# A change to a kernel

A Trainium2 kernel in Tile. Each change is traced through the code before it is run; then its result is given, and at the end why.

## The inputs

From the reference program:

~~~python
D_MODEL = 1024
BATCH = 1
SEQ = 2048
DEPTH = 2
GRID_W = 64
CTX_LEN = 256
EPS = 1e-6
NEG_INF = -1e30
f32 = jnp.float32
SSD_HEADS = 16
SSD_HEAD_DIM = 64
SSD_GROUPS = 2
SSD_STATE = 128
SSD_CONV = 5
SSD_CHUNK = 128
SSD_INNER = SSD_HEADS * SSD_HEAD_DIM
SSD_BC = SSD_GROUPS * SSD_STATE
SSD_XBC = SSD_INNER + 2 * SSD_BC
ATT_HEADS = 16
ATT_KV_HEADS = 4
ATT_HEAD_DIM = 64
WINDOW = 128
ATT_BLOCK = 128
ROPE_THETA = 10000.0
ATT_Q = ATT_HEADS * ATT_HEAD_DIM
ATT_KV = 2 * ATT_KV_HEADS * ATT_HEAD_DIM
EVEN_SPLITS = [SSD_INNER,
               SSD_INNER + SSD_XBC,
               SSD_INNER + SSD_XBC + 2 * SSD_HEADS,
               SSD_INNER + SSD_XBC + 2 * SSD_HEADS + ATT_Q,
               SSD_INNER + SSD_XBC + 2 * SSD_HEADS + ATT_Q + ATT_KV]
EVEN_IN = SSD_INNER + SSD_XBC + 2 * SSD_HEADS + ATT_Q + ATT_KV + ATT_Q
EVEN_OUT = SSD_INNER + ATT_Q
S5_WIDTH = 1024
S5_GROUP_CH = 16
S5_GROUPS = S5_WIDTH // S5_GROUP_CH
S5_STATE = 64
N_ODD = DEPTH // 2
~~~

The reference program's inputs, by name, type and shape:

~~~text
x: float32 [1, 2048, 1024]
c: float32 [1, 1024]
ctx: float32 [1, 256, 1024]
c_ctx: float32 [1024]
e_norm_w: float32 [1, 1024]
e_ada_w: float32 [1, 1024, 3072]
e_ada_b: float32 [1, 3072]
e_w_in: float32 [1, 1024, 5152]
e_conv_w: float32 [1, 5, 1536]
e_conv_b: float32 [1, 1536]
e_dt_bias: float32 [1, 2, 16]
e_a_log: float32 [1, 2, 16]
e_d_skip: float32 [1, 16]
e_ssd_norm_w: float32 [1, 1024]
e_sink: float32 [1, 16]
e_w_out: float32 [1, 2048, 1024]
o_norm_w: float32 [1, 1024]
o_ada_w: float32 [1, 1024, 3072]
o_ada_b: float32 [1, 3072]
o_w_in: float32 [1, 1024, 2048]
o_lam_re: float32 [1, 2, 64, 64]
o_lam_im: float32 [1, 2, 64, 64]
o_log_step: float32 [1, 2, 64]
o_b_re: float32 [1, 64, 64, 16]
o_b_im: float32 [1, 64, 64, 16]
o_c_re: float32 [1, 64, 16, 64]
o_c_im: float32 [1, 64, 16, 64]
o_d_skip: float32 [1, 1024]
o_glu_w: float32 [1, 1024, 1024]
o_glu_b: float32 [1, 1024]
o_w_out: float32 [1, 1024, 1024]
final_norm_w: float32 [1024]
~~~

## The kernel

This version passes the check below. Parts that the changes do not touch are left out, as marked.

~~~python
import numpy as np
from contextlib import ExitStack
import concourse.bass as bass
import concourse.tile as tile
from concourse import mybir
F32 = mybir.dt.float32
F32R = mybir.dt.float32r
BF = mybir.dt.bfloat16
I32 = mybir.dt.int32
AF = mybir.ActivationFunctionType
ALU = mybir.AluOpType
AX = mybir.AxisListType
PSUM = bass.MemoryType.PSUM
# ... lines 14 to 19 stand in the diff
NT = L // P
EPS = 1e-6
NH = 16
TT = 768
NEG = -1e30
def dap(t, off, dims):
    return bass.AP(tensor=t.tensor, offset=t.offset + off, ap=[list(d) for d in dims])
class Proj:
    def __init__(self, net, w, ld, xp, wp, pp, wb=3, lead=0.1):
        self.wb, self.lead = wb, lead
        self.net, self.w_d, self.ld, self.xp, self.wp, self.pp = net, w, ld, xp, wp, pp
        self.X = {}
    def feat(self, *a, **k):
        return Feat(self, *a, **k)
    def tok(self, *a, **k):
# ... lines 35 to 41 stand in the diff
        def load():
            for ch in todo[:2]:
                if ch not in rows:
                    rows[ch] = prep(ch)
        def builds():
            while True:
# ... lines 48 to 51 left out
                ch = todo.pop(0)
# ... lines 53 to 59 stand in the diff
            while ch not in self.X:
# ... lines 61 to 67 stand in the diff
                yield blk.cost
        for n, blk in enumerate(S[:K]):
            blk.end()
            if hook:
                hook(n)
        for n, blk in enumerate(S):
# ... lines 74 to 84 left out
            last = n + 1 < len(S) and S[n + 1].chunks != blk.chunks
            for ci, ch in enumerate(blk.chunks):
                while ch not in self.X:
                    next(bg)
                for _ in blk.chunk(ci, ch):
                    next(bg)
                if last:
                    del self.X[ch]
                yield blk.cost
            blk.end()
class Feat:
    cost = 2.6
    def __init__(self, pj, col, evac, end=None, M=P, chunks=(0, 1, 2)):
# ... lines 98 to 104 stand in the diff
        for k in range(8):
            self.pj.net.mm3(ps[0:self.M], wh[:, k, :], wl[:, k, :], xh[:, k, :], xl[:, k, :], k == 0, k == 7)
            yield
        self.evac(ci, ps)
    def end(self):
# ... lines 110 to 114 left out
        pj = self.pj
# ... lines 116 to 118 left out
        xh, xl = self.pj.X[ch]
        for t in range(2):
            ps = self.pj.pp.tile([P, 256], F32, tag="mm", name="mm", bufs=2)
# ... lines 122 to 127 left out
class Net:
    def __init__(self, tc, ins, outs, dbg=None):
        self.tc, self.nc, self.i, self.o, self.dbg = tc, tc.nc, ins, outs, dbg or {}
        self.due, self.st, self.done = [], [], set()
    def scr(self, name, shape, dt=F32):
        if name in self.dbg:
            return self.dbg[name]
        return self.tc.dram_tile(shape, dt, name=name)[:]
    def pool(self, name, **kw):
        return self.tc.tile_pool(name=name, reuse_waits="tile", **kw)
    def rsqrt(self, pool, v, n, tag):
# ... lines 139 to 144 left out
        for _ in range(3):
# ... lines 146 to 148 left out
            nc.vector.tensor_tensor(y, y, t, ALU.mult)
# ... lines 150 to 162 stand in the diff
        mm = self.nc.tensor.matmul
        mm(ps, lhsT=ah, rhs=bh, start=first, stop=False)
        mm(ps, lhsT=ah, rhs=bl, start=False, stop=False)
        mm(ps, lhsT=al, rhs=bh, start=False, stop=last)
# ... lines 167 to 172 left out
            self.ident = c.tile([P, P], F32, name="ident")
# ... lines 174 to 181 left out
    def scratch(self):
# ... lines 183 to 207 left out
        self.gin_d = s("gin_d", [64, P, 512])
# ... lines 209 to 230 stand in the diff
    def modrow(self, tile_, l, m, p, c0=0, n=D):
        self.nc.sync.dma_start(tile_, dap(self.mod_d, ((0 if l == "e" else 6) + m * 3 + p) * D + c0, [[0, P], [1, n]]))
        return tile_
    def load_rows(self, x, src):
        for (r0, sr) in (src if isinstance(src, list) else [(0, src)]):
            self.nc.sync.dma_start(x[r0:r0 + sr.shape[0], :], sr)
    def row_scale(self, pool, xs, out, junk=None):
# ... lines 238 to 245 left out
    def x_load(self, pool, src):
        x = pool.tile([P, D], F32, name="xin", bufs=4)
        self.load_rows(x, src)
        return x
# ... lines 250 to 267 stand in the diff
                if j == 0:
                    yield
            nc.scalar.activation(xh[:, k:k + 2, :], xm, AF.Copy)
            self.lo(nc.vector, xl[:, k:k + 2, :], xm, xh[:, k:k + 2, :])
            yield
        out.append((xh, xl))
    def even_in(self):
        nc, i, tc = self.nc, self.i, self.tc
        with ExitStack() as st:
# ... lines 277 to 284 left out
            def xsrc(t):
                return i["ctx"][t * P:(t + 1) * P, :] if t < 2 else i["x"][(t - 2) * P:(t - 1) * P, :]
            T4 = lambda tag: sp.tile([P, D], F32, tag=tag, name=tag, bufs=2)
            rst = cp.tile([P, NT], F32, name="rst")
            x0 = []
            for t in range(6):
# ... lines 291 to 308 stand in the diff
                for kk in range(2):
                    nc.tensor.transpose(pt[:, kk, :], br[:, kk * P:(kk + 1) * P], self.ident)
                for m in range(2):
# ... lines 312 to 335 stand in the diff
                return t
# ... lines 337 to 340 left out
            tri_x = cp.tile([P, P], F32, name="trix")
# ... lines 342 to 352 stand in the diff
            scl = self.modrow(cp.tile([P, D], F32, name="scl"), "e", 0, 1)
            nwr = T4("y")
            nc.sync.dma_start(nwr, dap(i["e_norm_w"], 0, [[0, P], [1, D]]))
            nc.vector.scalar_tensor_tensor(scl, scl, 1.0, nwr, op0=ALU.add, op1=ALU.mult)
            dtb = row("dtb", i["e_dt_bias"], 32)
# ... lines 358 to 365 stand in the diff
            pj = Proj(self, w_in, 5152, xp, wp, pp)
            thr = lambda th: range(3 * th, 3 * th + 3)
            def silu_out(ps, out):
                tz = vp.tile([P, 256], F32, tag="tz", name="tz")
                nc.scalar.activation(tz, ps, AF.Tanh, scale=0.5)
                nc.vector.scalar_tensor_tensor(out, tz, 1.0, ps, op0=ALU.add, op1=ALU.mult)
            def conv_block(th, b):
# ... lines 373 to 384 left out
                def evac(ci, ps):
                    if ci == 0:
                        R = o["R"] = vp.tile([P, 904], F32, name="cR")
# ... lines 388 to 394 left out
                    nc.scalar.activation(o["R"][:, put(ci):put(ci) + 256], ps, AF.Copy)
                def conv():
                    R = o["R"]
                    if th < 2:
# ... lines 399 to 409 stand in the diff
                    nc.vector.scalar_tensor_tensor(tg[:, :n], tg[:, :n], 1.0, acc[:, :n], op0=ALU.add, op1=ALU.mult)
# ... lines 411 to 417 left out
                            ps = pp.tile([P, 4, P], F32, tag="tp", name="tp", bufs=2)
                            for q in range(m):
                                nc.tensor.transpose(ps[:, q, :], tg[:, (q0 + q) * P:(q0 + q + 1) * P], self.ident)
                            ev = vp.tile([P, 4, P], F32, tag="cE", name="cE")
# ... lines 422 to 433 left out
                            self._zt = vp.tile([P, 2, 256], F32, tag="cE", name="zt")
# ... lines 435 to 450 left out
                        self._zt = vp.tile([P, 2, 256], F32, tag="cE", name="zt")
# ... lines 452 to 460 left out
            def sequence():
# ... lines 462 to 466 left out
                return S
            def dtblk(th):
                dT = [None]
                def evac(ci, ps):
                    if ci == 0:
                        dT[0] = vp.tile([P, 896], F32, tag="cT", name="dT")[0:32, 0:TT]
                    nc.scalar.activation(dT[0][:, ci * 256:ci * 256 + 256], ps[0:32, :], AF.Copy)
                return pj.feat(2560, evac, lambda: self.after(5.0, lambda: self.dt_part(th, dT[0], dtb, ab, tri_x, ones)), M=32, chunks=thr(th))
            def hook(n):
                if n in (1, 14):
                    stats(n // 13 + 1)
            def stream1():
                yield from pj.stream(sequence(), prep, hook)
            FW = 2.0
            def stream2():
                Q = []
                for c in range(NT):
                    yield ("wait", ("xbc", 0 if c < 5 else 1 if c < 11 else 2))
                    st = {}
                    for q in range(4):
                        self.ssd_fa(c, q, st)
                        Q.append((c, q, st))
                        if len(Q) > 2:
                            self.ssd_fb(*Q.pop(0))
                        yield FW
                for x in Q:
                    self.ssd_fb(*x)
                    yield FW
                for c in (1, 0) + tuple(range(17, 1, -1)):
                    if c > 1:
                        yield ("wait", ("z", c // 6))
                    for _ in self.ssd_ba(c):
                        yield 1
                yield ("wait", ("z", 0))
                for c in (1, 0):
                    self.ssd_gt()
                    self.ssd_gate(c, None)
                    yield 2
# ... lines 505 to 511 stand in the diff
        self.due.append((self.clk + us, fn))
    def tick(self, us):
        self.clk += us
        while True:
# ... lines 516 to 520 left out
            x[1]()
# ... lines 522 to 529 stand in the diff
        while x in self.st and x[2] > 0:
            if x[3] is not None:
                if self.pe < x[3][1] if x[3][0] == "until" else x[3] not in self.done:
# ... lines 533 to 547 left out
        while x in self.st:
            x[2] = 1.0
            self.turn(x)
    def merge(self, main):
        for y in main:
# ... lines 553 to 559 stand in the diff
        while self.st:
# ... lines 561 to 564 left out
    def dt_part(self, th, dT, dtb, ab, tri_x, ones):
        nc, vp, pp = self.nc, self.vp, self.pp
        c0 = th * 6
        ps = pp.tile([P, 6, 32], F32, tag="tp", name="tp", bufs=2)
# ... lines 569 to 571 left out
        T = lambda n: vp.tile(sh, F32, name=n, bufs=1)
        dt = self.s_dt[:, c0:c0 + 6, :]
        bc = lambda r: r[:, None, :].to_broadcast(sh)
        V = nc.vector
# ... lines 576 to 579 left out
        V.tensor_scalar(s, e, 2.0, None, op0=ALU.add)
# ... lines 581 to 588 left out
        V.tensor_scalar(v, v, 0.0, None, op0=ALU.max)
        V.scalar_tensor_tensor(dt, u, 2.0, v, op0=ALU.mult, op1=ALU.add)
# ... lines 591 to 593 left out
            pf = pp.tile([P, 6, 32], F32, tag="mm", name="mm", bufs=2)
            nc.tensor.matmul(pf[:, :, 0:16], lhsT=self.maskU, rhs=v[:, :, 0:16], start=True, stop=True)
            nc.tensor.matmul(pf[:, :, 16:32], lhsT=tri_x, rhs=v[:, :, 16:32], start=True, stop=True)
            pt = pp.tile([P, 6, 32], F32, tag="tp", name="tp", bufs=2)
# ... lines 598 to 613 left out
                pr = pp.tile([P, 4, P], F32, tag="tp", name="tp", bufs=2)
# ... lines 615 to 620 left out
        nc, sp = self.nc, self.sp
        tk = slice(c * P, (c + 1) * P)
        xs = sp.tile([P, D], F32, name="xs", bufs=2)
# ... lines 624 to 630 left out
        nc, sp = self.nc, self.sp
        xw = sp.tile([P, D], F32, tag="xw", name="xw", bufs=2)
# ... lines 633 to 645 left out
        ps = self.pp.tile([P, 512], F32, tag="s3", name="st", bufs=3)
        nc.tensor.matmul(ps, lhsT=bt[:, g * P:(g + 1) * P], rhs=xw[:, gs], start=True, stop=True)
# ... lines 648 to 654 left out
        nc, pp = self.nc, self.pp
        ps = pp.tile([P, 512], F32, tag="s3", name="off", bufs=3)
        nc.tensor.matmul(ps, lhsT=ct[:, g, :], rhs=self.hst[d][:, g * 512:g * 512 + 512], start=True, stop=True)
# ... lines 658 to 661 left out
        nc, sp, pp = self.nc, self.sp, self.pp
        V, G = nc.vector, nc.gpsimd
# ... lines 664 to 677 left out
        cU, cL = st["c"]
# ... lines 679 to 681 left out
        rb = sp.tile(sh, F32, name="rb", bufs=2)
        nc.sync.dma_start(rf, dap(self.prow_d, (c * 32 + h0) * P, [[0, P], [P, 4], [1, P]]))
        nc.sync.dma_start(rb, dap(self.prow_d, (c * 32 + 16 + h0) * P, [[0, P], [P, 4], [1, P]]))
        col = lambda a, d: a[:, c, d * 16 + h0:d * 16 + h0 + 4][:, :, None].to_broadcast(sh)
# ... lines 686 to 699 left out
        nc, sp, pp = self.nc, self.sp, self.pp
        xs, ct, bt = st["l"]
# ... lines 702 to 704 left out
            st["py"] = pp.tile([P, 8, 64], F32, tag="yd", name="yd")
        py = st["py"]
# ... lines 707 to 721 left out
    def ssd_ba(self, c):
        nc, sp = self.nc, self.sp
        xs, ct, bt = self.ssd_load(c)
# ... lines 725 to 727 left out
        xw = self.ssd_xw(1, c, xs)
        h = self.ssd_decay(1, c)
        yield
        for g in range(2):
            gs = slice(g * 512, g * 512 + 512)
            if self.hst[1] is not None:
                t = sp.tile([P, 512], F32, tag="yt", name="yt", bufs=2)
                self.ssd_off(1, c, g, ct, t)
                nc.vector.tensor_tensor(y[:, gs], y[:, gs], t, ALU.add)
            self.ssd_state(1, g, h, xw, bt)
            if g == 0:
                yield
                self.ssd_gt()
        yield
        if "y_d" in self.dbg:
            nc.sync.dma_start(self.dbg["y_d"][tk, :], y)
        if c < 2:
            nc.sync.dma_start(self.yp_d[tk, :], y)
# ... lines 746 to 748 left out
    def ssd_gate(self, c, y):
        nc, sp = self.nc, self.sp
# ... lines 751 to 754 left out
        z = sp.tile([P, D], F32, tag="xw", name="z", bufs=2)
# ... lines 756 to 762 left out
        nc.scalar.activation(z, z, AF.Copy, scale=r)
        self.gz = c, z
    def ssd_gt(self):
        if self.gz is None:
            return
        nc, (c, z) = self.nc, self.gz
        self.gz = None
        for hb in range(2):
            ps = self.pp.tile([P, 4, P], F32, tag="tp", name="tp", bufs=2)
            for k in range(4):
                kk = hb * 4 + k
                nc.tensor.transpose(ps[:, k, :], z[:, kk * P:(kk + 1) * P], self.ident)
            ev = self.sp.tile([P, 4, P], F32, tag="yt", name="yev", bufs=2)
            nc.vector.tensor_tensor(ev, ps, self.nwc[:, hb * 4:hb * 4 + 4, None].to_broadcast([P, 4, P]), ALU.mult)
            nc.sync.dma_start(dap(self.ysT_d, hb * 4 * P * L + c * P, [[L, P], [P * L, 4], [1, P]]), ev)
    def attention(self):
        nc, i, tc = self.nc, self.i, self.tc
        V, G, A, T = nc.vector, nc.gpsimd, nc.scalar, nc.tensor
# ... lines 781 to 792 stand in the diff
            sink = cp.tile([P, NH], F32, name="sink")
# ... lines 794 to 819 stand in the diff
                return x
            def kprep(kt):
                x = raw(self.k_d, kt, 2, "kraw")
                s0 = slot(kt) * P
                for par in range(2):
                    src = x[par * 64:par * 64 + 64]
                    for half in range(2):
                        hs = slice(half * 64, half * 64 + 64)
                        kh = K1[hs, par::2, s0:s0 + P]
# ... lines 829 to 848 stand in the diff
                return dict(q=qprep(qt), nm=wk.tile([P, NH], F32, name="nm"), sm=wk.tile([P, NH], F32, name="sm"),
                            o=wk.tile([P, 8, P], F32, name="o"))
            def band(qt):
                if qt < 2:
# ... lines 853 to 862 left out
                ps = pp.tile([P, 1024], F32, tag="S", name="S", bufs=2)
# ... lines 864 to 894 left out
            def tr(Ps, j):
                pt = pp.tile([P, 4, P], F32, tag="pt", name="pt", bufs=2)
                for n, h4 in enumerate((0, 2, 1, 3)):
                    T.transpose(pt[:, n, :], Ps[h4][:, j * P:(j + 1) * P], self.ident)
                th = wk.tile([P, 4, P], F32R, name="th", bufs=LAG + 1 + HOLD)
                tl = wk.tile([P, 4, P], F32R, name="tl", bufs=LAG + 1 + HOLD)
                A.activation(th, pt, AF.Copy)
# ... lines 902 to 910 stand in the diff
                lo = wk.tile([64, 512], F32, name="olo", bufs=1)
                A.activation(lo, pv[64:128, :], AF.Copy)
                V.tensor_copy(hi, pv[0:64, :])
                for par in range(2):
                    cs = slice(par * 256, par * 256 + 256)
                    G.tensor_tensor(d["o"][par * 64:par * 64 + 64, 2 * hk:2 * hk + 2, :].rearrange("p a b -> p (a b)"),
                                    hi[:, cs], lo[:, cs], ALU.add)
            def finish(qt):
# ... lines 919 to 925 left out
                def rest():
                    pr = pp.tile([P, 4, P], F32, tag="pt", name="fx", bufs=2)
                    T.transpose(pr[0:NH, 0, :], r, self.ident)
# ... lines 929 to 958 stand in the diff
                        (qt, hk), Pp = prev
                        kts = band(qt) + [0, 1]
# ... lines 961 to 981 left out
            LAG, HOLD = 2, 1
            def pv_step(x):
                d, qt, hk, kt, hl, first, last = x
                if first:
                    d["pv"] = pp.tile([P, 512], F32, tag="pv", name="pv", bufs=1)
                pvm(d["pv"], kt, hk, hl, first, last)
                if last:
                    pv_out(qt, hk, d["pv"])
                    if hk == 3:
                        finish(qt)
            pieces = [("e", 2, q) for q in range(4)] + [("o", p_, q) for p_ in range(3) for q in range(4)]
            def ada_load():
                if not pieces:
# ... lines 995 to 1007 stand in the diff
                (l, p_, q), w, b, n = z
                ps = pp.tile([P, 512], F32, tag="f", name="af", bufs=1)[:, 0:64]
                self.ada(ps, lambda k: w[:, k, :])
# ... lines 1011 to 1015 left out
            def half_proj():
# ... lines 1017 to 1034 stand in the diff
                    X = xprep(0)
                    z = None
                    for t in range(NT):
                        if z:
                            ada_mm(z)
                            yield 1.5
                        z = ada_load() if t + 1 < NT else None
                        xh, xl = X
                        if t + 1 < NT:
                            X = xprep(t + 1)
                        ps = pp.tile([P, 512], F32, tag="f", name="f", bufs=1)
# ... lines 1046 to 1056 stand in the diff
        self.gen = self.add(self.s5_gen(self.right.enter_context), GEN, 18 * 10.4 + 21 + 2 * 62)
        self.merge(self.late_main())
        self.left.close()
        self.right.close()
    def late_main(self):
        self.rows = ExitStack()
# ... lines 1063 to 1065 left out
        yield from self.odd_proj()
        self.rows.close()
        yield from self.glu()
# ... lines 1069 to 1076 stand in the diff
        gate = self.modrow(ww.tile([P, D], F32, name="gate3"), "e", 1, 2)
        def xprep(t):
            x = wk.tile([P, 8, P], F32, name="x3", bufs=1)
            nc.sync.dma_start(x, dap(self.att_d, t * P, [[L, P], [P * L, 8], [1, P]]))
            xh = wk.tile([P, 8, P], F32R, name="x3h")
            xl = wk.tile([P, 8, P], F32R, name="x3l")
# ... lines 1083 to 1085 left out
        X = xprep(0)
        W = []
# ... lines 1088 to 1098 left out
        for t in range(NT):
# ... lines 1100 to 1104 left out
            if t + 1 < NT:
                X = xprep(t + 1)
# ... lines 1107 to 1129 left out
    def s5_gen(self, e):
        nc, i = self.nc, self.i
        V, G, A, T = nc.vector, nc.gpsimd, nc.scalar, nc.tensor
# ... lines 1133 to 1135 left out
        cp = e(self.pool("g_c", bufs=1, side="right"))
        wk = e(self.pool("g_w", bufs=2, side="right"))
        pp = e(self.pool("g_p", bufs=2, space=PSUM, side="right"))
        sc = [wk.tile([64, 8, P], F32, tag="O", name="g64", bufs=4) for _ in range(2)]
        lr, li, dt, ang, mag, a, b, ki, sn, cs, ar, ai, nr, den, cr, ci = [sc[n // 8][:, n % 8, :] for n in range(16)]
# ... lines 1141 to 1143 left out
        ls = cp.tile([64, 2], F32, name="ls")
# ... lines 1145 to 1189 left out
        ps = pp.tile([P, 4, 64], F32, tag="gp", name="gp")
# ... lines 1191 to 1222 left out
        C = cp.tile([P, 2, 32, 16], F32, name="C")
# ... lines 1224 to 1252 left out
        NB = 2
# ... lines 1254 to 1339 left out
    def odd_proj(self):
        nc, i = self.nc, self.i
        V, G, A, T = nc.vector, nc.gpsimd, nc.scalar, nc.tensor
        e = self.left.enter_context
        xt = e(self.pool("o1t", bufs=1))
        wp = e(self.pool("o1w", bufs=3))
        vp = e(self.pool("o1v", bufs=2))
        pp = e(self.pool("o1p", bufs=1, space=PSUM))
        xp = self.rp
        cp = e(self.pool("o1c", bufs=1))
        pj = Proj(self, i["o_w_in"], 2048, xt, wp, pp, 2, 2.0)
        rst = cp.tile([P, 16], F32, name="rst")
        scl = self.modrow(cp.tile([P, D], F32, name="scl"), "o", 0, 1)
        shr = self.modrow(cp.tile([P, D], F32, name="shr"), "o", 0, 0)
# ... lines 1354 to 1387 left out
                tz = vp.tile([P, 256], F32, name="tz")
# ... lines 1389 to 1394 left out
        S = [ublk(ch, b) for ch in parts[:3] for b in range(8)] + [gblk(ch, b) for ch in (parts[2], parts[1], parts[3]) for b in range(8)]
# ... lines 1396 to 1407 left out
    def s5_in(self, e):
        nc = self.nc
        V, G, A, T = nc.vector, nc.gpsimd, nc.scalar, nc.tensor
# ... lines 1411 to 1449 left out
    def s5_scan(self):
        V, NJ = self.nc.vector, 144
        def slots(k):
            return k, (15 - k if k < 16 else 159 - k)
        def hv(Bu, k, swap=False):
            f, b = slots(k)
            base = Bu[:, 0, 0, :, 0]
            W = NJ + 1
# ... lines 1458 to 1486 left out
    def s5_out(self, e):
        nc = self.nc
        V, G, A, T = nc.vector, nc.gpsimd, nc.scalar, nc.tensor
# ... lines 1490 to 1492 left out
        wk = e(self.pool("s5w", bufs=4, side="right"))
        pp = e(self.pool("s5q", bufs=4, space=PSUM, side="right"))
# ... lines 1495 to 1503 left out
        ld = [load(g) for g in range(3)]
# ... lines 1505 to 1511 left out
            hs = wk.tile([P, 2, P], F32, name="hs", bufs=3)
# ... lines 1513 to 1533 left out
        R = []
# ... lines 1535 to 1545 left out
        V, G, A, T = nc.vector, nc.gpsimd, nc.scalar, nc.tensor
# ... lines 1547 to 1670 left out
    cos, sin = np.cos(ang.astype(f)), np.sin(ang.astype(f))
# ... lines 1672 to 1697 left out
~~~

## The check

Each version is built for the chip and then run in the instruction-level simulator with its race detector on. The run must end, and the outputs must be finite and agree with the reference within bounds. A version can fail by a data race, a semaphore race, a deadlock, NaN or inf, wrong values, a read of memory that it has not written, or a refusal by the build. The simulator fills memory that was never written with NaN and refuses most reads of bytes that still belong to an earlier tile. Tile gives a tile its slot at its first write; tiles of one tag take their slots in the order in which the code first writes them, while other ready work may be reordered; a deadlock over slots is found when the kernel is built.

## Change 1, to the kernel above

~~~diff
--- before.py
+++ after.py
@@ -14,6 +14,9 @@
 P = 128
 D = 1024
 GEN = 217.0
+LEAD = 0.0
+CTX = 5
+SSD_END, SSD_SLOW = 30.0, 0.8
 IN_SPAN, OUT_SPAN = 40.0, 240.0
 LC, LX = 256, 2048
 L = LC + LX
@@ -35,7 +38,12 @@
         return Tok(self, *a, **k)
     def build(self, rows, ch):
         out = []
-        yield from self.net.xT_chunk(self.xp, self.pp, *rows, 3, out)
+        if callable(rows):
+            x = rows()
+            yield from self.net.xT_mod(*x)
+            out = [x[0]]
+        else:
+            yield from self.net.xT_chunk(self.xp, self.pp, *rows, 3, out)
         self.X[ch] = out[0]
     def stream(self, S, prep, hook=None):
         rows, todo, ahead = {}, list(S[0].chunks), None
@@ -53,7 +61,7 @@
                 yield from self.build(rows.pop(ch), ch)
                 load()
         bg = builds()
-        K = self.wb
+        K = self.wb + (S[0].M < P)
         for blk in S[:K]:
             blk.begin()
         for ci, ch in enumerate(S[0].chunks):
@@ -61,7 +69,7 @@
                 next(bg)
                 yield self.lead
             for n, blk in enumerate(S[:K]):
-                if ci + 1 == len(S[0].chunks) and n == 1:
+                if ci + 1 == len(S[0].chunks) and n == K - self.wb + 1:
                     S[K].begin()
                 for _ in blk.chunk(ci, ch):
                     next(bg)
@@ -98,7 +106,8 @@
         self.pj, self.col, self.evac, self.fin, self.M, self.chunks = pj, col, evac, end, M, chunks
     def begin(self):
         pj = self.pj
-        self.w = pj.net.weight(pj.wp, dap(pj.w_d, self.col, [[pj.ld, P], [P * pj.ld, 8], [1, self.M]]), [P, 8, self.M], "w", pj.wb)
+        self.w = pj.net.weight(pj.wp, dap(pj.w_d, self.col, [[pj.ld, P], [P * pj.ld, 8], [1, self.M]]), [P, 8, self.M], "w", pj.wb,
+                               to=(pj.net.vp, "tz", "tz") if self.M < P else None)
     def chunk(self, ci, ch):
         (wh, wl), (xh, xl) = self.w, self.pj.X[ch]
         ps = self.pj.pp.tile([P, 256], F32, tag="mm", name="mm", bufs=2)
@@ -150,13 +159,14 @@
         return y
     def lo(self, eng, out, x, hi):
         eng.tensor_tensor(out, x, hi.bitcast(F32), ALU.subtract)
-    def weight(self, pool, src, shape, tag, bufs, dma=None):
+    def weight(self, pool, src, shape, tag, bufs, dma=None, to=None):
         nc = self.nc
         w = pool.tile(shape, F32, tag=tag, name=tag, bufs=2)
         (dma or nc.sync).dma_start(w, src)
-        wh = pool.tile(shape, F32R, tag=tag + "h", name=tag + "h", bufs=bufs)
+        pool, th, tl = to or (pool, tag + "h", tag + "l")
+        wh = pool.tile(shape, F32R, tag=th, name=tag + "h", bufs=2 if to else bufs)
         nc.scalar.activation(wh, w, AF.Copy)
-        wl = pool.tile(shape, F32R, tag=tag + "l", name=tag + "l", bufs=bufs)
+        wl = pool.tile(shape, F32R, tag=tl, name=tag + "l", bufs=2 if to else bufs)
         self.lo(nc.gpsimd, wl, w, wh)
         return wh, wl
     def mm3(self, ps, ah, al, bh, bl, first=True, last=True):
@@ -209,22 +219,32 @@
         self.lag_d = s("lag_d", [64, 16, 496])
     def silu_c(self, c):
         nc, i = self.nc, self.i
-        cv = c.tile([P, 8, 2], F32, name="cv")
-        nc.sync.dma_start(cv[:, :, 0:1], dap(i["c"], 0, [[1, P], [P, 8], [1, 1]]))
-        nc.sync.dma_start(cv[:, :, 1:2], dap(i["c_ctx"], 0, [[1, P], [P, 8], [1, 1]]))
+        self.sv = c.tile([P, 8, 32], F32, name="cvs")
+        raw = self.sv.rearrange("p a b -> p (a b)")[0:104, 0:P]
+        r0 = 0
+        for n, m in (("e_conv_w", 60), ("e_conv_b", 12), ("e_ssd_norm_w", 8), ("e_norm_w", 8), ("c", 8), ("c_ctx", 8)):
+            nc.sync.dma_start(raw[r0:r0 + m], dap(i[n], 0, [[P, m], [1, P]]))
+            r0 += m
+        vec = c.tile([P, 104], F32, name="vecs")
+        with self.pool("condp", bufs=1, space=PSUM) as pp:
+            pt = pp.tile([P, 104], F32, name="cvp")
+            nc.tensor.transpose(pt, raw, self.ident[0:104, 0:104])
+            nc.vector.tensor_copy(vec, pt)
+        self.cw, self.cbv, self.nwc, self.nwe = vec[:, 0:60], vec[:, 60:72], vec[:, 72:80], vec[:, 80:88]
+        cv = vec[:, 88:104].rearrange("p (m k) -> p k m", m=2)
         th = c.tile([P, 8, 2], F32, name="cvt")
         nc.scalar.activation(th, cv, AF.Tanh, scale=0.5)
-        self.sv = c.tile([P, 8, 32], F32, name="cvs")
         nc.vector.memset(self.sv, 0.0)
         nc.vector.scalar_tensor_tensor(th, th, 1.0, cv, op0=ALU.add, op1=ALU.mult)
         nc.vector.tensor_scalar(self.sv[:, :, 0:2], th, 0.5, None, op0=ALU.mult)
-    def ada(self, ps, w):
+    def ada(self, ps, w, between=lambda: None):
         n = ps.shape[-1]
         for k in range(8):
             wk = w(k)
             for j in range(4):
                 self.nc.tensor.matmul(ps[32 * j:32 * j + 32, :], lhsT=self.sv[:, k, :], rhs=wk[:, j * n:(j + 1) * n],
                                       start=k == 0, stop=k == 7, tile_position=(0, 32 * j))
+            between()
     def modcol(self, tile_, l, m, p):
         self.nc.sync.dma_start(tile_, dap(self.mod_d, ((0 if l == "e" else 6) + m * 3 + p) * D, [[1, P], [P, 8]]))
         return tile_
@@ -250,18 +270,39 @@
     def x_mod(self, x, r, scale, shift, eng):
         self.nc.vector.scalar_tensor_tensor(x, x, r, scale, op0=ALU.mult, op1=ALU.mult)
         eng.tensor_tensor(x, x, shift, ALU.add)
+    def xT_tiles(self, pool, width, bufs):
+        return tuple(pool.tile([P, 8, width], F32R, name=n, bufs=bufs) for n in ("xTh", "xTl"))
+    def xT_put(self, ps, xt, k, j):
+        for t, x in enumerate(xt):
+            self.nc.tensor.transpose(ps[:, j, t * P:(t + 1) * P], x[:, (k + j) * P:(k + j + 1) * P], self.ident)
+    def xT_raw(self, pp, xt, x):
+        for k in range(0, 8, 2):
+            ps = pp.tile([P, 2, len(xt) * P], F32, tag="tp", name="tp", bufs=2)
+            for j in range(2):
+                self.xT_put(ps, xt, k, j)
+            self.nc.scalar.activation(x[1][:, k:k + 2, :].bitcast(F32), ps, AF.Copy)
+            yield
+    def xT_mod(self, x, mod):
+        nc = self.nc
+        xh, xl = x
+        for k in range(0, 8, 2):
+            xm = mod[2]()
+            for j in range(2):
+                nc.vector.tensor_scalar(xm[:, j], xl[:, k + j, :].bitcast(F32), mod[0][:, k + j:k + j + 1],
+                                        mod[1][:, k + j:k + j + 1], op0=ALU.mult, op1=ALU.add)
+            nc.scalar.activation(xh[:, k:k + 2, :], xm, AF.Copy)
+            self.lo(nc.gpsimd if k % 4 else nc.vector, xl[:, k:k + 2, :], xm, xh[:, k:k + 2, :])
+            yield
     def xT_chunk(self, pool, pp, xt, mod, bufs, out):
         nc = self.nc
         width = len(xt) * P
-        xh = pool.tile([P, 8, width], F32R, name="xTh", bufs=bufs)
-        xl = pool.tile([P, 8, width], F32R, name="xTl", bufs=bufs)
+        xh, xl = self.xT_tiles(pool, width, bufs)
         for k in range(0, 8, 2):
             ps = xm = pp.tile([P, 2, width], F32, tag="tp", name="tp", bufs=2)
             if mod:
                 xm = mod[2]()
             for j in range(2):
-                for t, x in enumerate(xt):
-                    nc.tensor.transpose(ps[:, j, t * P:(t + 1) * P], x[:, (k + j) * P:(k + j + 1) * P], self.ident)
+                self.xT_put(ps, xt, k, j)
                 if mod:
                     nc.vector.tensor_scalar(xm[:, j], ps[:, j], mod[0][:, k + j:k + j + 1], mod[1][:, k + j:k + j + 1],
                                             op0=ALU.mult, op1=ALU.add)
@@ -291,18 +332,28 @@
                 x0.append(T4("y") if t < 2 else xp.tile([P, D], F32, name="xin", bufs=4))
                 self.load_rows(x0[t], xsrc(t))
             self.row_scale(xp, x0, rst[:, 0:6], junk=lambda: vp.tile([P, 896], F32, tag="cT", name="cT", bufs=2).bitcast(BF)[:, 0:D])
+            raw = [self.xT_tiles(xp, 256, 3) for _ in range(3)]
+            def raws():
+                for ch in range(3):
+                    x = x0[2 * ch:2 * ch + 2]
+                    for t in range(2):
+                        nc.scalar.activation(x[t], x[t], AF.Copy, scale=rst[:, 2 * ch + t:2 * ch + t + 1])
+                    yield from self.xT_raw(pp, x, raw[ch])
+            rg = raws()
             mod = cp.tile([P, 2, 2, 8], F32, name="mod")
-            nw = cp.tile([P, 8], F32, name="nwe")
-            nc.sync.dma_start(nw, dap(i["e_norm_w"], 0, [[1, P], [P, 8]]))
             for p in (1, 0):
                 br = vp.tile([P, 256], F32, tag="tz", name="adab")
                 nc.sync.dma_start(br, dap(i["e_ada_b"], p * D, [[256, 4], [0, 32], [1, 256]]))
                 def wt(k):
-                    w = T4(("xs", "xw", "h")[(k + p) % 3])
+                    n = 8 * (1 - p) + k
+                    if 6 <= n < 12:
+                        w = raw[n // 2 - 3][0].bitcast(F32).rearrange("p (h k) t -> p h (k t)", h=2)[:, n % 2]
+                    else:
+                        w = T4(("xs", "xw", "h")[n % 3])
                     nc.sync.dma_start(w, i["e_ada_w"][k * P:(k + 1) * P, p * D:(p + 1) * D])
                     return w
                 ps = pp.tile([P, 512], F32, tag="s3", name="adap", bufs=3)[:, 0:256]
-                self.ada(ps, wt)
+                self.ada(ps, wt, lambda: next(rg, None))
                 nc.vector.tensor_tensor(br, ps, br, ALU.add)
                 nc.sync.dma_start(dap(self.mod_d, p * D, [[256, 4], [1, 256]]), br[0:P:32])
                 pt = pp.tile([P, 2, P], F32, tag="tp", name="tp", bufs=2)
@@ -312,24 +363,27 @@
                     o = mod[:, m, 1 - p].rearrange("p (j k) -> p j k", k=2)
                     src = pt.rearrange("p k (j c) -> p j k c", c=32)[:, :, :, m]
                     if p:
-                        nc.vector.scalar_tensor_tensor(o, src, 1.0, nw.rearrange("p (j k) -> p j k", k=2), op0=ALU.add, op1=ALU.mult)
+                        nc.vector.scalar_tensor_tensor(o, src, 1.0, self.nwe.rearrange("p (j k) -> p j k", k=2), op0=ALU.add, op1=ALU.mult)
                     else:
                         nc.vector.tensor_copy(o, src)
+            for _ in rg:
+                pass
             def stats(th):
                 self.row_scale(xp, [(lambda t=t: self.x_load(xp, xsrc(6 * th + t))) for t in range(6)], rst[:, 6 * th:6 * th + 6])
             def prep(ch):
-                x = x0[2 * ch:2 * ch + 2] if 2 * ch < len(x0) else [self.x_load(xp, xsrc(2 * ch + t)) for t in range(2)]
-                cols = ch == 0 or bool(x0)
-                if ch == 2:
-                    x0.clear()
+                m = 0 if ch else 1
+                cols = mod[:, m, 0], mod[:, m, 1], lambda: vp.tile([P, 2, 256], F32, tag="cE", name="xTm")
+                if raw:
+                    z = raw.pop(0)
+                    return lambda: (z, cols)
+                x = [self.x_load(xp, xsrc(2 * ch + t)) for t in range(2)]
                 for t in range(2):
                     r = rst[:, 2 * ch + t:2 * ch + t + 1]
-                    if cols:
+                    if ch:
+                        self.x_mod(x[t], r, scl, shr, nc.gpsimd)
+                    else:
                         nc.scalar.activation(x[t], x[t], AF.Copy, scale=r)
-                    else:
-                        self.x_mod(x[t], r, scl, shr, nc.gpsimd)
-                m = 0 if ch else 1
-                return x, (mod[:, m, 0], mod[:, m, 1], lambda: vp.tile([P, 2, 256], F32, tag="cE", name="xTm")) if cols else None
+                return x, None if ch else cols
             def row(name, src, n):
                 t = cp.tile([P, n], F32, name=name)
                 nc.sync.dma_start(t, dap(src, 0, [[0, P], [1, n]]))
@@ -342,11 +396,7 @@
             nc.sync.dma_start(tri_x, i["k_upx"])
             ones = cp.tile([P, P], F32, name="ones")
             nc.vector.memset(ones, 1.0)
-            cw = cp.tile([P, 12, 5], F32, name="cw")
-            for j in range(5):
-                nc.sync.dma_start(cw[:, :, j:j + 1], dap(i["e_conv_w"], j * 1536, [[1, P], [P, 12], [1, 1]]))
-            cbv = cp.tile([P, 12], F32, name="cbv")
-            nc.sync.dma_start(cbv, dap(i["e_conv_b"], 0, [[1, P], [P, 12]]))
+            cw, cbv = self.cw, self.cbv
             nc.vector.tensor_scalar(cw, cw, 0.5, None, op0=ALU.mult)
             nc.vector.tensor_scalar(cbv, cbv, 0.5, None, op0=ALU.mult)
             shr = self.modrow(cp.tile([P, D], F32, name="shr"), "e", 0, 0)
@@ -358,8 +408,6 @@
             ab = row("ab", i["e_a_log"], 32)
             nc.scalar.activation(ab, ab, AF.Exp)
             self.dskip = row("dskip", i["e_d_skip"], NH)
-            self.nwc = cp.tile([P, 8], F32, name="nwc")
-            nc.sync.dma_start(self.nwc, dap(i["e_ssd_norm_w"], 0, [[1, P], [P, 8]]))
             s_dt, s_nP, s_de, s_yo, s_cd = [cp.tile([P, NT, 32], F32, name=n) for n in ("s_dt", "s_P", "s_de", "s_yo", "s_cd")]
             self.s_dt, self.s_P, self.s_de, self.s_yo, self.s_cd = s_dt, s_nP, s_de, s_yo, s_cd
             self.hst = {0: None, 1: None}
@@ -399,11 +447,10 @@
                         nc.sync.dma_start(self.carry_d[th, b], R[:, end - 130:end])
                     acc = vp.tile([P, 896], F32, name="cA", bufs=1)
                     for (s, m, q) in segs:
-                        nc.vector.tensor_scalar(acc[:, q:q + m], R[:, s:s + m], cw[:, b, 0:1], cbv[:, b:b + 1],
-                                                op0=ALU.mult, op1=ALU.add)
+                        nc.scalar.activation(acc[:, q:q + m], R[:, s:s + m], AF.Identity, bias=cbv[:, b:b + 1], scale=cw[:, b:b + 1])
                     for j in range(1, 5):
                         for (s, m, q) in segs:
-                            nc.vector.scalar_tensor_tensor(acc[:, q:q + m], R[:, s + j:s + j + m], cw[:, b, j:j + 1],
+                            nc.vector.scalar_tensor_tensor(acc[:, q:q + m], R[:, s + j:s + j + m], cw[:, 12 * j + b:12 * j + b + 1],
                                                            acc[:, q:q + m], op0=ALU.mult, op1=ALU.add)
                     tg = vp.tile([P, 896], F32, tag="cT", name="cT", bufs=2)
                     nc.scalar.activation(tg[:, :n], acc[:, :n], AF.Tanh)
@@ -505,7 +552,7 @@
                 self.ssd_gt()
             net = self
             self.gz = None
-            self.add(stream2(), 74 * FW + 76, 3 * (13 * 7.8 + 3 * 5 * 5.2 + 18 * 7.8))
+            self.add(stream2(), 74 * FW + 76, 3 * (13 * 7.8 + 3 * 5 * 5.2 + 18 * 7.8) - SSD_END, (("xbc", 2), SSD_SLOW))
             self.merge(stream1())
     clk = pe = 0.0
     def after(self, us, fn):
@@ -522,8 +569,8 @@
     def flush(self):
         while self.due:
             self.tick(1.0)
-    def add(self, g, n, span):
-        x = [g, n, 0.0, None, span]
+    def add(self, g, n, span, slow=(None, 1.0)):
+        x = [g, n, 0.0, None, span, slow]
         self.st.append(x)
         return x
     def turn(self, x):
@@ -553,7 +600,7 @@
             self.tick(y)
             self.pe += y
             for x in list(self.st):
-                x[2] += y * (max(x[1], 0) / x[4] if x[4] > 0 else 9.0)
+                x[2] += y * (max(x[1], 0) / x[4] if x[4] > 0 else 9.0) * (x[5][1] if x[5][0] not in self.done else 1.0)
                 x[4] -= y
                 self.turn(x)
         self.flush()
@@ -781,12 +828,15 @@
         RING = 6
         with ExitStack() as st:
             e = st.enter_context
+            hp = e(self.pool("e2h", bufs=2))
             cp = e(self.pool("e2c", bufs=1))
             wk = e(self.pool("e2w", bufs=2))
+            kp = e(self.pool("e2k", bufs=1))
+            qp = e(self.pool("e2q", bufs=2))
             pp = e(self.pool("e2p", bufs=1, space=PSUM))
             identb = cp.tile([P, P], BF, name="identb")
             V.tensor_copy(identb, self.ident)
-            maskf = wk.tile([P, 2, P], F32, tag="qraw", name="maskf")
+            maskf = qp.tile([P, 2, P], F32, tag="qraw", name="maskf")
             nc.sync.dma_start(maskf, i["k_band"].rearrange("p (a b) -> p a b", a=2))
             maskb = cp.tile([P, 2, P], BF, name="maskb")
             V.tensor_copy(maskb, maskf)
@@ -794,26 +844,27 @@
             nc.sync.dma_start(sink, dap(i["e_sink"], 0, [[0, P], [1, NH]]))
             nsink = cp.tile([P, NH], F32, name="nsink")
             V.tensor_scalar(nsink, sink, -1.0, None, op0=ALU.mult)
-            K1 = cp.tile([P, 4, (RING + 2) * P], F32R, name="K1")
-            KL = cp.tile([P, 4, (RING + 2) * P], F32R, name="KL")
+            K1 = kp.tile([P, 4, (RING + 2) * P], F32R, name="K1")
+            KL = kp.tile([P, 4, (RING + 2) * P], F32R, name="KL")
             VV = {}
             def slot(kt):
                 return RING + kt if kt < 2 else (kt - 2) % RING
             def rope(x, xs_, kt, n):
                 t0 = (kt - 2) * P
-                cs = wk.tile([P, P], F32, name="cos", bufs=2)
-                sn = wk.tile([P, P], F32, name="sin", bufs=2)
+                cs = qp.tile([P, P], F32, name="cos", bufs=2)
+                sn = qp.tile([P, P], F32, name="sin", bufs=2)
                 nc.sync.dma_start(cs, i["k_cos"][:, t0:t0 + P])
                 nc.sync.dma_start(sn, i["k_sin"][:, t0:t0 + P])
                 b = lambda t: t[:, None, :].to_broadcast([P, n, P])
-                G.tensor_tensor(x, x, b(cs), ALU.mult)
-                G.tensor_tensor(xs_, xs_, b(sn), ALU.mult)
-                G.tensor_tensor(x, x, xs_, ALU.add)
+                E = V if kt < 4 else G
+                E.tensor_tensor(x, x, b(cs), ALU.mult)
+                E.tensor_tensor(xs_, xs_, b(sn), ALU.mult)
+                E.tensor_tensor(x, x, xs_, ALU.add)
             def raw(src, kt, n, tag):
-                x = wk.tile([P, n, P], F32, tag=tag, name=tag)
+                x = qp.tile([P, n, P], F32, tag=tag, name=tag)
                 nc.sync.dma_start(x, dap(src, kt * P, [[L, P], [P * L, n], [1, P]]))
                 if kt >= 2:
-                    y = wk.tile([P, n, P], F32, tag=tag + "s", name=tag + "s")
+                    y = qp.tile([P, n, P], F32, tag=tag + "s", name=tag + "s")
                     for h in range(4):
                         nc.sync.dma_start(y[h * 32:h * 32 + 32], dap(src, kt * P + (h ^ 1) * 32 * L, [[L, 32], [P * L, n], [1, P]]))
                     rope(x, y, kt, n)
@@ -829,20 +880,20 @@
                         A.activation(kh, src, AF.Copy)
                     for half in range(2):
                         hs = slice(half * 64, half * 64 + 64)
-                        self.lo(G, KL[hs, par::2, s0:s0 + P], src, K1[par * 64:par * 64 + 64, par::2, s0:s0 + P])
-                v = wk.tile([P, 4, 64], F32, name="vraw")
+                        self.lo(V if kt < 4 else G, KL[hs, par::2, s0:s0 + P], src, K1[par * 64:par * 64 + 64, par::2, s0:s0 + P])
+                v = qp.tile([P, 4, 64], F32, name="vraw")
                 nc.sync.dma_start(v, self.v_d[kt * P:(kt + 1) * P, :].rearrange("p (a b) -> p a b", a=4))
-                vv = (cp if kt < 2 else wk).tile([P, 4, P], F32R, name=f"vv{kt}" if kt < 2 else "vv", bufs=1 if kt < 2 else 5)
+                vv = qp.tile([P, 4, P], F32R, name=f"vv{kt}" if kt < 2 else "vv", bufs=1 if kt < 2 else 5)
                 A.activation(vv[:, :, 0:64], v, AF.Copy)
                 self.lo(G, vv[:, :, 64:128], v, vv[:, :, 0:64])
                 VV[kt] = vv
             def qprep(qt):
                 x = raw(self.q_d, qt, 8, "qraw")
-                sA = wk.tile([P, 8, P], F32R, name="sA")
-                sB = wk.tile([P, 8, P], F32R, name="sB")
+                sA = qp.tile([P, 8, P], F32R, name="sA")
+                sB = qp.tile([P, 8, P], F32R, name="sB")
                 for s_, hs, ls in ((sA, slice(0, 64), slice(64, 128)), (sB, slice(64, 128), slice(0, 64))):
                     A.activation(s_[hs], x[hs], AF.Copy)
-                    self.lo(G, s_[ls], x[hs], s_[hs])
+                    self.lo(V if qt < 4 else G, s_[ls], x[hs], s_[hs])
                 return sA, sB
             st_ = {}
             def tile_start(qt):
@@ -902,9 +953,8 @@
                 V.tensor_tensor(tl, pt, th.bitcast(F32), ALU.subtract)
                 return th, tl
             def pvm(pv, kt, hk, hl, first, last):
-                lv = VV[kt][:, hk, :]
-                T.matmul(pv, lhsT=lv, rhs=hl[0].rearrange("p a b -> p (a b)"), start=first, stop=False)
-                T.matmul(pv, lhsT=lv, rhs=hl[1].rearrange("p a b -> p (a b)"), start=False, stop=last)
+                for x, t in enumerate(hl):
+                    T.matmul(pv, lhsT=VV[kt][:, hk, :], rhs=t.rearrange("p a b -> p (a b)"), start=first and x == 0, stop=last and x == 1)
             def pv_out(qt, hk, pv):
                 d = st_[qt]
                 hi = wk.tile([64, 512], F32, name="ohi", bufs=1)
@@ -929,30 +979,26 @@
                     rs = wk.tile([NH, P], F32, name="rs_")
                     V.tensor_scalar(rs, pr[0:NH, 0, :], 0.5, None, op0=ALU.mult)
                     nc.sync.dma_start(self.rr_d[qt], rs)
-                    rb = wk.tile([P, 8, P], F32, tag="qraws", name="rb_")
+                    rb = qp.tile([P, 8, P], F32, tag="qraws", name="rb_")
                     for par in range(2):
                         nc.sync.dma_start(rb[par * 64:par * 64 + 64], dap(self.rr_d, (qt * NH + par) * P, [[0, 64], [2 * P, 8], [1, P]]))
-                    g = wk.tile([P, 8, P], F32, tag="qraw", name="gt")
+                    g = qp.tile([P, 8, P], F32, tag="qraw", name="gt")
                     nc.sync.dma_start(g, dap(self.g_d, qt * P, [[L, P], [P * L, 8], [1, P]]))
                     G.tensor_tensor(g, g, rb, ALU.mult)
                     G.tensor_tensor(d["o"], d["o"], g, ALU.mult)
                     nc.sync.dma_start(dap(self.att_d, qt * P, [[L, P], [P * L, 8], [1, P]]), d["o"])
                 self.after(4.0, rest)
             def main():
-                st_[0] = tile_start(0)
-                kprep(0)
-                kprep(1)
                 prev = None
                 pend = []
                 since = [9]
-                units = [(qt, hk) for qt in range(NT) for hk in range(4)] + [None]
+                units = [(qt, hk) for qt in ORDER for hk in range(4)] + [None]
                 for u in units:
                     if u and u[1] == 0 and 4 <= u[0] + 2 < NT:
                         kprep(u[0] + 2)
-                    if u and u[0] == 0 and u[1] in (1, 2):
-                        kprep(u[1] + 1)
-                    if u and u[1] == 1 and u[0] + 1 < NT:
-                        st_[u[0] + 1] = tile_start(u[0] + 1)
+                    if u and u[1] == 1 and u[0] != ORDER[-1]:
+                        q = ORDER[ORDER.index(u[0]) + 1]
+                        st_[q] = tile_start(q)
                     Ps = []
                     n = 0
                     if prev:
@@ -995,13 +1041,13 @@
                     return None
                 l, p_, q = x = pieces.pop(0)
                 c0 = p_ * D + q * 256
-                w = wk.tile([P, 8, 256], F32, name="aw", bufs=1)
+                w = hp.tile([P, 8, 256], F32, name="aw", bufs=1)
                 nc.sync.dma_start(w, dap(i[l + "_ada_w"], c0, [[3 * D, P], [P * 3 * D, 8], [1, 256]]))
-                b = wk.tile([P, 64], F32, name="ab", bufs=1)
+                b = hp.tile([P, 64], F32, name="ab", bufs=1)
                 nc.sync.dma_start(b, dap(i[l + "_ada_b"], c0, [[64, 4], [0, 32], [1, 64]]))
                 n = None
                 if p_ == 1:
-                    n = wk.tile([P, 64], F32, name="an", bufs=1)
+                    n = hp.tile([P, 64], F32, name="an", bufs=1)
                     nc.sync.dma_start(n, dap(i[l + "_norm_w"], q * 256, [[64, 4], [0, 32], [1, 64]]))
                 return x, w, b, n
             def ada_mm(z):
@@ -1017,18 +1063,18 @@
                 for half in range(2):
                     W = []
                     for k in range(8):
-                        w = wk.tile([P, 512], F32, name="w3", bufs=2)
+                        w = hp.tile([P, 512], F32, name="w3", bufs=2)
                         nc.sync.dma_start(w, i["e_w_out"][k * P:(k + 1) * P, half * 512:half * 512 + 512])
-                        wh = cp.tile([P, 512], F32R, name=f"wh{k}")
-                        wl = cp.tile([P, 512], F32R, name=f"wl{k}")
+                        wh = hp.tile([P, 512], F32R, name=f"wh{k}", bufs=1)
+                        wl = hp.tile([P, 512], F32R, name=f"wl{k}", bufs=1)
                         A.activation(wh, w, AF.Copy)
                         self.lo(V, wl, w, wh)
                         W.append((wh, wl))
                     def xprep(t):
-                        x = wk.tile([P, 8, P], F32, name="x3", bufs=1)
+                        x = hp.tile([P, 8, P], F32, name="x3", bufs=1)
                         nc.sync.dma_start(x, dap(self.ysT_d, t * P, [[L, P], [P * L, 8], [1, P]]))
-                        xh = wk.tile([P, 8, P], F32R, name="x3h", bufs=2)
-                        xl = wk.tile([P, 8, P], F32R, name="x3l", bufs=2)
+                        xh = hp.tile([P, 8, P], F32R, name="x3h", bufs=2)
+                        xl = hp.tile([P, 8, P], F32R, name="x3l", bufs=2)
                         A.activation(xh, x, AF.Copy)
                         self.lo(G, xl, x, xh)
                         return xh, xl
@@ -1046,11 +1092,19 @@
                         for k in range(8):
                             self.mm3(ps, xh[:, k, :], xl[:, k, :], W[k][0], W[k][1], k == 0, k == 7)
                             yield 0.65
-                        y = wk.tile([P, 512], F32, name="y3", bufs=1)
+                        y = hp.tile([P, 512], F32, name="y3", bufs=1)
                         V.tensor_copy(y, ps)
                         nc.sync.dma_start(self.part_d[t * P:(t + 1) * P, half * 512:half * 512 + 512], y)
                         yield 0.2
-            self.add(half_proj(), 2 * 18 * 5.4 + 16 * 1.5, 440)
+            ORDER = [q for q in range(2, NT) if q < CTX] + [0, 1] + [q for q in range(2, NT) if q >= CTX]
+            st_[ORDER[0]] = tile_start(ORDER[0])
+            for kt in range(4):
+                kprep(kt)
+            hp_ = half_proj()
+            lead = 0.0
+            while lead < LEAD:
+                lead += next(hp_)
+            self.add(hp_, 2 * 18 * 5.4 + 16 * 1.5 - lead, 460)
             self.merge(main())
     def late(self):
         self.left, self.right = ExitStack(), ExitStack()
@@ -1069,8 +1123,8 @@
     def out_proj(self, e):
         nc, i = self.nc, self.i
         V, G, A, T = nc.vector, nc.gpsimd, nc.scalar, nc.tensor
+        wk = e(self.pool("e3k", bufs=2))
         ww = e(self.pool("e3w", bufs=1))
-        wk = e(self.pool("e3k", bufs=2))
         pp = e(self.pool("e3p", bufs=2, space=PSUM))
         ss = ww.tile([P, NT], F32, name="ss3")
         row = lambda n: self.rp.tile([P, D], F32, tag="xin", name=n, bufs=4)
~~~

### Trace

1. Hunks in order.
- Constants LEAD 0.0, CTX 5, SSD_END, SSD_SLOW.
- `build`: callable rows go to `xT_mod`.
- `stream`: K grows by one when `S[0].M < P`; the `S[K].begin()` trigger moves.
- `Feat.begin` and `weight`: narrow blocks put wh and wl in `vp`, tag "tz", bufs 2.
- `silu_c`: six vectors load into the bytes of `sv`, are transposed through PSUM pool "condp", and land in `vec`.
- `ada`: `between()` after each k.
- New `xT_tiles`, `xT_put`, `xT_raw`, `xT_mod`.
- `even_in`: three raw xTh/xTl pairs; ada weights n=6..11 land in raw xTh; `prep` is rewritten; cw, cbv, nwc, nwe come from `vec`.
- Conv tap 0 moves to ScalarE; cw index is 12j+b.
- `add`/`merge`: a slow factor.
- `attention`: pools hp, kp, qp; V replaces G for early tiles; `pvm` becomes a loop; ORDER; four kpreps up front.
- `out_proj`: pool order.

2. `silu_c`. Row counts 60+12+8+8+8+8 = 104. `sv` has 256 columns, so `[0:104, 0:P]` is inside and fully written before the transpose. e_conv_w is 5×1536; row r holds elements 128r onward, so element j·1536+b·128+p sits at row 12j+b, which matches `cw[:, 12 * j + b...]`. c sits at columns 88..95 and c_ctx at 96..103; "(m k) -> p k m" gives cv[p,k,m], the old layout. The memset of `sv` follows the transpose read on the same tile, so it is tracked. `pt` [128,104] fp32 is 416 B, within one bank. The in-place halving touches columns 0..71 only.

3. Ada weights in raw xTh. n runs 0..7 for p=1 and 8..15 for p=0. n=6,7 give raw[0][0], n=8,9 raw[1][0], n=10,11 raw[2][0]. Each half is [P, 4·256 = 1024], the width of a weight row. `xT_raw` writes only `x[1]`, so weights and raw data do not overlap. `xT_mod` overwrites xh later, after the ada matmuls read it. The DMA destination is a float32 view, so it is not a cast on the sync queue. The tile itself is declared F32R, and float32 data is written through a bitcast; whether the builder objects, the Trainium skill does not say.

4. First-write order under the xTh and xTl tags. xTl: raw 0, 1, 2 at `between` calls 1, 5, 9. xTh: n=6, 8, 10. Three tiles fit three slots each. The twelve yields of `rg` are used up by p=0, k=3; later calls return None. Each "tp" tile [P,2,256] fp32 is 2 KiB and is released by its copy. For p=1, `pt` comes after eight such tiles, all of which complete on their own.

5. x0 slots. x0[0..1] use "y", x0[2..5] the four "xin" slots. All are now scaled and transposed before the stream, so they are released earlier than before. `nwr = T4("y")` gets a slot after the chunk 0 transposes. `rst[:, 0:6]` is written before `raws` runs.

6. `xT_mod`. k=0: xm[:, j] = xl[k+j]·scale+shift, xh = round(xm), xl = xm − xh. The read of xl comes before its overwrite in the same k pair. `mod` is fully written before `prep`. `k % 4` sends k=2, 6 to GpSimd; xm comes from `vp` in SBUF, so that is legal. The yield count falls from eight to four per chunk; `while ch not in self.X: next(bg)` absorbs this.

7. `prep`. The first three calls pop raw 0, 1, 2. That needs calls for ch 0, 1, 2 in that order. `load` walks `todo[:2]` from `S[0].chunks`, and the old code relied on x0 until ch 2, which fits. A later ch=0 call loads, scales and returns `cols`, as the old code did; ch>0 uses `x_mod` with None. Both agree with the old branches.

8. Does "tz" close a slot cycle? `dtblk` has M=32, so its wh and wl take both "tz" slots until its third chunk has been multiplied. wh is [P,8,32] fp32r, 1 KiB, the same size as [P,256] fp32. The two `br` tiles are finished beforehand. The hazard is a `silu_out` tz written in code order between dt's begin and dt's last chunk: it would wait for dt matmuls that stand behind it through the "mm" slots.
- If dt is S[0], as the change to K suggests, K=4. The loop runs ci=0..2 over S[0..3]. A block among S[1..3] that calls `silu_out` would deadlock. Conv blocks evacuate with `AF.Copy` into "cR" and use "cT", not "tz".
- For th=1, 2, dt begins ahead of its chunks. Blocks between its begin and its chunks are the risk.
- `sequence` and stream lines 74 to 84 are left out, so the order is not visible.

9. "w" slots with K=4. S[1..3] fill three wh/wl slots. `S[4].begin()` fires at ci=2, n=4−3+1=2, after S[1]'s last chunk is issued, so a slot is freed by earlier work. For `odd_proj`, K=wb=2 and n=1, unchanged. This needs `M` on whatever S[0] is, and Feat has it.

10. Conv tap 0. Identity with pointer bias and scale computes R·cw+cbv; both are [P,1] fp32 in SBUF. Later VectorE taps read `acc` under tracking. The ScalarE neighbours are Copy and Tanh.

11. ORDER = [2,3,4,0,1,5,...,17]. kprep(0..3) runs up front. Unit qt=2 preps 4, qt=3 preps 5, qt=4 preps 6; qt=0 and 1 prep nothing (2, 3 < 4); qt=5 preps 7. Each band qt−1..qt+1 is ready in time.
- K ring: kt 2..7 take slots 0..5; kprep(8) at qt=6 overwrites kt 2, last read by qt=3.
- "vv", bufs 5: kt 2..6 fill them. kprep(7) at unit (5,0) needs vv2 gone; last reader qt=3, long issued. kprep(8) at (6,0) needs vv3, last reader qt=4. kprep(9) at (7,0) needs vv4, last reader qt=5, a full tile earlier, as in the old steady state.
- sA/sB: `tile_start` follows ORDER, one ahead, two slots. The last tile is still 17.

12. New VectorE `lo` calls. In kprep, `src` starts at par·64 and the K1 operand also at par·64. In qprep, `x[hs]` and `s_[hs]` share a start. So both inputs start in the same quadrant, and the hang pattern of the Trainium skill, "VectorE: DVE Perf Modes", does not arise; only the output shifts by 64 partitions, at a quadrant boundary. Rope operands all start at partition 0.

13. `pvm` flags: x=0 start=first, stop False; x=1 start False, stop=last. Identical. LEAD 0.0 skips the while loop. "qraw" and "qraws" moved together into qp, bufs 2, so the sharing is unchanged. Space: even_in drops nw, cw, cbv, nwc and gains `vec` at 416 B; no new large tag appears.

14. Pacing. The slow factor shifts the interleave of stream 2; its waits remain. `out_proj` only swaps pool order.

15. Weighing. No printed line yields a certain fault. The possible ones are a "tz" slot deadlock (step 8, order unseen) and a refusal over the F32R views (step 3). The riskiest new access is the weight load into `raw[...][0]`, closed by `xT_raw` writing only `x[1]` and `xT_mod` writing xh afterwards. A pass is expected.

Verdict before the run: it passes the check (chance of passing: 62 in 100).

### Result

The version deadlocked.

~~~text
DeadlockException: Deadlock detected!
Tile cR_594 (needed by I-595, InstMemset from kernel.py::437) is waiting for a slot of tag 'cR' (without tag= or offset=, a tile's tag is its name) of pool 'e1v' (bufs=2); all of that tag's slots are held by cR_536, cR_565.
Tile xin_1992 (needed by I-1993, InstDMACopy from kernel.py::256) is waiting for a slot of tag 'xin' (without tag= or offset=, a tile's tag is its name) of pool 'e1x' (bufs=4); all of that tag's slots are held by xin_1759, xin_1761, xin_1767, xin_1769.
Tile cA_867 (needed by I-868, InstActivation from kernel.py::450) is waiting for a slot of tag 'cA' (without tag= or offset=, a tile's tag is its name) of pool 'e1v' (bufs=1); all of that tag's slots are held by cA_813.
Tile wh_756 (needed by I-757, InstActivation from kernel.py::168) is waiting for a slot of tag 'wh' (without tag= or offset=, a tile's tag is its name) of pool 'e1w' (bufs=3); all of that tag's slots are held by wh_408, wh_414, wh_420.
Tile w_1038 (needed by I-1039, InstDMACopy from kernel.py::165) is waiting for a slot of tag 'w' (without tag= or offset=, a tile's tag is its name) of pool 'e1w' (bufs=2); all of that tag's slots are held by w_754, w_898.
Tile mm_702 (needed by I-703, InstMatmult from kernel.py::174) is waiting for a slot of tag 'mm' (without tag= or offset=, a tile's tag is its name) of pool 'e1p' (bufs=2); all of that tag's slots are held by mm_569, mm_676.
If the tiles on a line above must be live at the same time, raise bufs= for their tag or give some of them another tag.
  line 1748, in kernel: with tile.TileContext(nc, schedule_with_timeline_sim=True) as tc:
~~~

## Trying a fix

The first line names tag 'cR' of pool 'e1v', bufs=2: cR_536 and cR_565 hold it, cR_594 waits. `K = self.wb + (S[0].M < P)` makes K 4, so beside the narrow block three convolution blocks lead; each takes its `R` at ci 0 and needs it until its convolution, after ci 2. The old K of 3 led two. mm_569 is S[3]'s ci 0 product and mm_676, likely, its ci 1; neither can be evacuated, so mm_702, 26 numbers on, gets no slot. The first two convolutions need products behind it. The remaining lines follow from this. A third buffer must live through the lead. A third cR slot costs 3616 bytes, in a total not printed; a `T4("xs")` slot of 4096 bytes is idle between the ada weights and the scan. Step 8 cleared cR without counting.

~~~diff
--- before.py
+++ after.py
@@ -418,4 +418,5 @@
                 nc.scalar.activation(tz, ps, AF.Tanh, scale=0.5)
                 nc.vector.scalar_tensor_tensor(out, tz, 1.0, ps, op0=ALU.add, op1=ALU.mult)
+            led = []
             def conv_block(th, b):
                 o = {}
@@ -433,5 +434,6 @@
                 def evac(ci, ps):
                     if ci == 0:
-                        R = o["R"] = vp.tile([P, 904], F32, name="cR")
+                        led.append(b)
+                        R = o["R"] = T4("xs")[:, 0:904] if len(led) == 3 else vp.tile([P, 904], F32, name="cR")
                         if th == 0:
                             nc.gpsimd.memset(R[:, 0:2], 0.0)
~~~

The third leading block no longer asks for a cR slot, so both held products can be evacuated and the lead runs on; K stays 4 and no space is added. The scan's own xs tiles likely come after this block's convolution, since they wait for the first third. Risks are left-out lines that need a whole tile in `R`, and a second fault that the deadlock hid, in the attention pools or ORDER. A pass is more likely than not. Chance of passing: 68 in 100.

The patched version was refused by the build.

~~~text
DOES NOT COMPILE: [INTERNAL_ERROR] [NCC_INLA001] Unhandled exception with message: === BIR verification failed ===
Reason: Instruction output is consumed by FP32r matmult I-450 but is not rounded to FP32r
Instruction: I-262
Opcode: DMACopy
Instruction Source: (DMACopy: I-262)Source Kernel "kernel:"File "kernel.py",line 353
Output index: 0
Argument AP:
Access Pattern: [[2048,128],[1,1024]]
Offset: 0
Memory Location: {xTh_176}@SB<0,58144>(128x8192)#Internal DebugInfo: <xTh_176||[128, 8, 256]>
[cut]
~~~

### A second try, on top of the first

The first try's cause held: the slot deadlock is gone, and a fault it hid now shows. Verification refuses I-262, a DMACopy at line 353, where `wt` loads ada rows: 1024 elements at offset 0 of xTh_176, a float32r tile that matmult I-450 consumes. The bytes are rewritten by `xT_mod` in between, yet the location as a whole is judged; the message is cut after that. Step 3 left this open. `xT_raw` makes the same slip in `xl`, an unrounded float32 write. Both need float32 tiles of their own. The weights take xTh slots. Raw chunks 0 and 1 take two of three xTl slots, so the third serves the first rounded `xl` and each freed one the next. Raw chunk 2 takes two xin slots, freed by chunk 1's transposes; three raws in xTl would lock.

~~~diff
--- before.py
+++ after.py
@@ -40,7 +40,5 @@
         out = []
         if callable(rows):
-            x = rows()
-            yield from self.net.xT_mod(*x)
-            out = [x[0]]
+            yield from self.net.xT_mod(self.xp, *rows(), out)
         else:
             yield from self.net.xT_chunk(self.xp, self.pp, *rows, 3, out)
@@ -281,17 +279,18 @@
             for j in range(2):
                 self.xT_put(ps, xt, k, j)
-            self.nc.scalar.activation(x[1][:, k:k + 2, :].bitcast(F32), ps, AF.Copy)
+            self.nc.scalar.activation(x[k // 4][:, k % 4:k % 4 + 2, :], ps, AF.Copy)
             yield
-    def xT_mod(self, x, mod):
+    def xT_mod(self, pool, x, mod, out):
         nc = self.nc
-        xh, xl = x
+        xh, xl = self.xT_tiles(pool, 256, 3)
         for k in range(0, 8, 2):
             xm = mod[2]()
             for j in range(2):
-                nc.vector.tensor_scalar(xm[:, j], xl[:, k + j, :].bitcast(F32), mod[0][:, k + j:k + j + 1],
+                nc.vector.tensor_scalar(xm[:, j], x[k // 4][:, k % 4 + j, :], mod[0][:, k + j:k + j + 1],
                                         mod[1][:, k + j:k + j + 1], op0=ALU.mult, op1=ALU.add)
             nc.scalar.activation(xh[:, k:k + 2, :], xm, AF.Copy)
             self.lo(nc.gpsimd if k % 4 else nc.vector, xl[:, k:k + 2, :], xm, xh[:, k:k + 2, :])
             yield
+        out.append((xh, xl))
     def xT_chunk(self, pool, pp, xt, mod, bufs, out):
         nc = self.nc
@@ -333,5 +332,10 @@
                 self.load_rows(x0[t], xsrc(t))
             self.row_scale(xp, x0, rst[:, 0:6], junk=lambda: vp.tile([P, 896], F32, tag="cT", name="cT", bufs=2).bitcast(BF)[:, 0:D])
-            raw = [self.xT_tiles(xp, 256, 3) for _ in range(3)]
+            wide = [xp.tile([P, 8, 256], F32, tag="xTh", name="adaw", bufs=3) for _ in range(3)]
+            raw = []
+            for ch in range(2):
+                xr = xp.tile([P, 8, 256], F32, tag="xTl", name="xraw", bufs=3)
+                raw.append((xr[:, 0:4, :], xr[:, 4:8, :]))
+            raw.append(tuple(xp.tile([P, 4, 256], F32, tag="xin", name="xraw2", bufs=4) for _ in range(2)))
             def raws():
                 for ch in range(3):
@@ -348,5 +352,5 @@
                     n = 8 * (1 - p) + k
                     if 6 <= n < 12:
-                        w = raw[n // 2 - 3][0].bitcast(F32).rearrange("p (h k) t -> p h (k t)", h=2)[:, n % 2]
+                        w = wide[n // 2 - 3].rearrange("p (h k) t -> p h (k t)", h=2)[:, n % 2]
                     else:
                         w = T4(("xs", "xw", "h")[n % 3])
~~~

No unrounded write now enters a tile that a float32r matmul consumes, and no slot is added. The xTl order is raw 0, raw 1, then rounded 0, 1, 2, each waiting only for earlier work; xin keeps two slots for later loads. Risks are a verifier that goes by address rather than by tile, which the shared tz slots would also meet, the space total, and wrong values or a race in the attention part, not yet run. Chance of passing: 66 in 100.

The patched version passed the check.

The pass bears out both repairs together; the `xl` half was never refused or tested alone, and the patched version was not run on a chip. The patch cures both faults and keeps K at 4. It gives up two free 'xin' slots: until chunk 2 is built, later row loads share the other two, and its raw data waits for chunk 1's transposes. The pass also shows that float32 and float32r tiles may share a tag, as in "tz". No further place shows.

## Why change 1 failed

Where blocks are interleaved chunk by chunk, a tag whose tile is taken at a block's first chunk and read after its last needs one slot for each of those blocks that takes such a tile, if the products that a block without a slot cannot evacuate fill the PSUM tag's slots ahead of products that the holders still need. `K = self.wb` = 3 protected 'cR' before the change: dt and two convolutions.

The second rule is the build's: an unrounded write like this DMA from a kernel input, into a tile that a float32r matmul consumes, is refused, even if rounded writes later replace the bytes. Before the change xTh and xTl received only the rounded writes of `xT_chunk`.

On a chip. The build stops while the instructions are being ordered, so no program exists and nothing reaches a chip.

The trace in hindsight. Step 8 stood at the fault: "Conv blocks evacuate with `AF.Copy` into "cR" and use "cT", not "tz"." It took K=4 and conv blocks in S[1..3], but tested only "tz". The printed `if ci == 0`, the `vp.tile` named "cR" and `blk.end()` after the loop show one more live tile than before. That deserved at least a conditional deadlock, although `sequence` and the default of `vp` are left out.

Step 9's "a slot is freed by earlier work" assumed that S[1]'s last chunk runs. It gets no "mm" slot. Step 15's expected pass rested on both steps.

The "tz" suspicion did not come true: the patched version keeps dt's weights there and passes. Step 3 named the F32R question and left it open, and step 15 listed it as possible; the second run made it a refusal. Step 3's test that weights and raw data do not overlap, and the later overwrite of xh, did not settle it, because the rewritten bytes did not save the tile. Step 15 was wrong to call the weight load into `raw[...][0]` closed on those grounds.

To carry over. When a change raises the number of blocks interleaved chunk by chunk, count every tile that a block takes at its first chunk and holds to its end, including those taken in `evac` callbacks, against that tag's bufs. Then follow a blocked evacuation back through the PSUM tag's slots in code order. Where a tile feeds a float32r matmul, check every write into it for rounding, not just the last.
